# A change to a kernel

A Trainium2 kernel in Tile. Each change is traced through the code before it is run; then its result is given, and at the end why.

## The inputs

From the reference program:

~~~python
D_MODEL = 1024
BATCH = 1
SEQ = 256
DEPTH = 2
ATTN_HEADS = 8
ATTN_HEAD_DIM = 128
ATTN_WIDTH = ATTN_HEADS * ATTN_HEAD_DIM
MOBA_BLOCK = 256
MOBA_TOPK = 3
MOBA_QUERY_BLOCK = 32
SSM_HEADS = 16
SSM_HEAD_DIM = 64
SSM_WIDTH = SSM_HEADS * SSM_HEAD_DIM
SSM_GROUPS = 2
SSM_STATE = 128
SSM_CONV = 4
SSM_CHUNK = 128
SSM_CONV_CH = SSM_WIDTH + 2 * SSM_GROUPS * SSM_STATE
SGU_GROUPS = 8
SGU_GROUP_DIM = 128
SGU_WIDTH = SGU_GROUPS * SGU_GROUP_DIM
SGU_CHUNK = 128
N_BRANCHES = 3
FFN_HIDDEN = 2816
NORM_EPS = 1e-6
IN_SIZES = (ATTN_WIDTH, ATTN_WIDTH, ATTN_WIDTH, SSM_WIDTH, SSM_CONV_CH, SSM_HEADS,
            SGU_WIDTH, SGU_WIDTH, N_BRANCHES * D_MODEL)
IN_COLS = sum(IN_SIZES)
kernel_name = "hybrid_moba_ssd_gmlp_macaron_block"
F32 = jnp.float32
_drawn_inputs = setup_inputs
def setup_inputs(seed: int = 0) -> dict:
    key = jax.random.key(seed)
    ks = jax.random.split(key, 32)
    L = DEPTH
    def nrm(k, shape, scale):
        return jax.random.normal(k, shape, F32) * scale
    def gain(k, shape):
        return 1.0 + 0.05 * jax.random.normal(k, shape, F32)
    dt0 = jnp.exp(jax.random.uniform(ks[9], (L, SSM_HEADS), F32)
                  * (jnp.log(0.1) - jnp.log(0.001)) + jnp.log(0.001))
    return {
        "x": jax.random.normal(ks[0], (BATCH, SEQ, D_MODEL), F32),
        "ffn1_pre_g": gain(ks[1], (L, D_MODEL)),
        "ffn1_w_gu": nrm(ks[2], (L, D_MODEL, 2 * FFN_HIDDEN), D_MODEL ** -0.5),
        "ffn1_w_down": nrm(ks[3], (L, FFN_HIDDEN, D_MODEL), FFN_HIDDEN ** -0.5),
        "ffn1_post_g": gain(ks[4], (L, D_MODEL)),
        "mix_pre_g": gain(ks[5], (L, D_MODEL)),
        "w_in": nrm(ks[6], (L, D_MODEL, IN_COLS), D_MODEL ** -0.5),
        "conv_w": nrm(ks[7], (L, SSM_CONV, SSM_CONV_CH), SSM_CONV ** -0.5),
        "conv_b": nrm(ks[8], (L, SSM_CONV_CH), 0.02),
        "dt_bias": dt0 + jnp.log(-jnp.expm1(-dt0)),
        "a_log": jnp.log(jax.random.uniform(ks[10], (L, SSM_HEADS), F32, 1.0, 16.0)),
        "d_skip": gain(ks[11], (L, SSM_HEADS)),
        "ssm_norm_g": gain(ks[12], (L, SSM_WIDTH)),
        "sgu_ln_g": gain(ks[13], (L, SGU_WIDTH)),
        "sgu_ln_b": nrm(ks[14], (L, SGU_WIDTH), 0.02),
        "sgu_w": nrm(ks[15], (L, SGU_GROUPS, SGU_CHUNK, SGU_CHUNK), SGU_CHUNK ** -0.5),
        "sgu_b": gain(ks[16], (L, SGU_GROUPS, SGU_CHUNK)),
        "p_attn": nrm(ks[17], (L, ATTN_WIDTH, D_MODEL), ATTN_WIDTH ** -0.5),
        "p_ssm": nrm(ks[18], (L, SSM_WIDTH, D_MODEL), SSM_WIDTH ** -0.5),
        "p_sgu": nrm(ks[19], (L, SGU_WIDTH, D_MODEL), SGU_WIDTH ** -0.5),
        "w_out": nrm(ks[20], (L, D_MODEL, D_MODEL), D_MODEL ** -0.5),
        "mix_post_g": gain(ks[21], (L, D_MODEL)),
        "ffn2_pre_g": gain(ks[22], (L, D_MODEL)),
        "ffn2_w_gu": nrm(ks[23], (L, D_MODEL, 2 * FFN_HIDDEN), D_MODEL ** -0.5),
        "ffn2_w_down": nrm(ks[24], (L, FFN_HIDDEN, D_MODEL), FFN_HIDDEN ** -0.5),
        "ffn2_post_g": gain(ks[25], (L, D_MODEL)),
    }
def setup_inputs(seed=0):
    import zlib
    import numpy as np
    out = dict(_drawn_inputs(seed))
    spreads = {}
    factors = {'conv_b': 2.718, 'sgu_ln_g': 3.265, 'sgu_ln_b': 8.0}
    for name, (base, spread) in spreads.items():
        noise = np.random.default_rng([zlib.crc32(name.encode()), seed]).standard_normal(out[name].shape)
        drawn = base * np.exp(spread * noise) if base else spread * noise
        out[name] = __import__('jax').numpy.asarray(drawn.astype(out[name].dtype))
    for name, factor in factors.items():
        out[name] = (out[name] * factor).astype(out[name].dtype)
    return out
~~~

## The kernel

This version passes the check below. Parts that the changes do not touch are left out, as marked.

~~~python
from contextlib import ExitStack
import numpy as np
import concourse.bass as bass
import concourse.tile as tile
from concourse import mybir
from concourse._compat import with_exitstack
F32 = mybir.dt.float32
F32R = mybir.dt.float32r
AF = mybir.ActivationFunctionType
ALU = mybir.AluOpType
AX = mybir.AxisListType
P = 128
L = 2
S = 256
NT = S // P
D = 1024
KD = D // P
FF = 2816
KF = FF // P
NH = 8
HD = 128
SH = 16
SP = 64
SG = 2
CT = 12
EPS = 1e-6
NEG = -1e30
C_GELU = 0.7978845608028654
A_GELU = 0.044715
FCH = [512] * 5 + [256]
C_ID, C_TRI, C_MASK, C_D0, C_D1, C_N = 0, 128, 256, 384, 512, 768
G_F1, G_MX, G_F2, G_SSM, G_CW, G_CB, G_SB, G_N = 0, 8, 16, 24, 32, 80, 92, 100
RAW, SPLIT, HOLD = 4, 8, 8
B4, B2 = 23, 6
@with_exitstack
def trunk(ctx, tc, a):
    nc = tc.nc
    V, A, G, T = nc.vector, nc.scalar, nc.gpsimd, nc.tensor
    cst = ctx.enter_context(tc.tile_pool(name="cst", bufs=1))
    ring = ctx.enter_context(tc.tile_pool(name="ring", bufs=1))
    big = ctx.enter_context(tc.tile_pool(name="big", bufs=1))
    sm = ctx.enter_context(tc.tile_pool(name="sm", bufs=2))
    psum = ctx.enter_context(tc.tile_pool(name="psum", bufs=1, space=bass.MemoryType.PSUM))
    ctx.enter_context(tc.manual_schedule())
    def b4(name, shape=(P, 1024), dt=F32):
        return big.tile(list(shape), dt, name=name, tag="b4", bufs=B4)
    def b2(name, shape=(P, 512), dt=F32):
        return big.tile(list(shape), dt, name=name, tag="b2", bufs=B2)
    def acc(name):
        return psum.tile([P, 1024], F32, name=name, tag="acc", bufs=3)
    def tr(name):
        return psum.tile([P, 512], F32, name=name, tag="tr", bufs=2)
    def small(name, n, dt=F32, bufs=2):
        return sm.tile([P, n], dt, name=name, tag=name, bufs=bufs)
    h = []
    for t in range(NT):
        ht = cst.tile([P, D], F32, name=f"h{t}")
        nc.sync.dma_start(ht, a["x"][t * P:(t + 1) * P, :])
        h.append(ht)
    con = cst.tile([P, C_N], F32, name="con")
    nc.scalar.dma_start(con, a["con"])
    ident, tri, mask = (con[:, o:o + P] for o in (C_ID, C_TRI, C_MASK))
    alibi = [con[:, C_D0:C_D1], con[:, C_D1:C_N]]
    par = cst.tile([P, L, G_N], F32, name="par")
    nc.gpsimd.dma_start(par, a["par"].rearrange("l p g -> p l g"))
    hpar = cst.tile([P, L, 3, SH], F32, name="hpar")
    nc.gpsimd.dma_start(hpar, bass.AP(tensor=a["hpar"].tensor, offset=a["hpar"].offset,
                                      ap=[[0, P], [1, L * 3 * SH]]))
    ones = cst.tile([P, P], F32, name="ones")
    G.memset(ones, 1.0)
    nhalf = cst.tile([P, 1], F32, name="nhalf")
    G.memset(nhalf, -0.5)
    trir = cst.tile([P, P], F32R, name="trir")
    def row(name, l, width=D):
        t = b4(f"row_{name}{l}")
        src = a[name]
        nc.gpsimd.dma_start(t[:, :width], bass.AP(tensor=src.tensor, offset=src.offset + l * width,
                                                  ap=[[0, P], [1, width]]))
        return t
    tasks = []
    def spawn(g, wait=0):
        e = [g, wait, False]
        tasks.append(e)
        return e
    def step(e):
        try:
            e[1] = next(e[0]) or 0
        except StopIteration:
            e[2] = True
            tasks.remove(e)
    def tick():
        for e in list(tasks):
            if e[2]:
                continue
            if e[1] > 0:
                e[1] -= 1
            else:
                step(e)
    def finish(*es):
        while any(not e[2] for e in es):
            for e in list(tasks):
                if not e[2]:
                    step(e)
# ... lines 104 to 115 left out
    NB = len(blocks)
    raws, parts = {}, {}
    todo = []
    def load(i):
        if i < NB:
            raws[i] = ring.tile([P, 1024], F32, name="raw", tag="raw", bufs=RAW)
            nc.sync.dma_start(raws[i], blocks[i])
    def split(i):
        if i >= NB:
            return
        hi = ring.tile([P, 1024], F32R, name="whi", tag="whi", bufs=SPLIT)
        lo = ring.tile([P, 1024], F32R, name="wlo", tag="wlo", bufs=SPLIT)
        w = raws.pop(i)
        A.copy(hi, w)
        V.tensor_tensor(lo, w, hi.bitcast(F32), op=ALU.subtract)
        parts[i] = (hi, lo)
        load(i + RAW)
    def done(i):
        del parts[i]
        todo.append(i + SPLIT)
    def pump():
        tick()
        while todo:
            split(todo.pop(0))
    pos = [0]
    def unit(i, t, items, xh, xl, dst):
        hi, lo = parts[i]
        for k, off, n, key, first, last in items:
            o = dst(key, t)[:, :n]
            T.matmul(o, xh(k, t), hi[:, off:off + n], start=first, stop=False)
            T.matmul(o, xh(k, t), lo[:, off:off + n], start=False, stop=False)
            T.matmul(o, xl(k, t), hi[:, off:off + n], start=False, stop=last)
    def gemm(items, xh, xl, dst, staggered=False, between=None):
        i0 = pos[0]
        pos[0] += len(items)
        if staggered:
            for t in range(NT):
                for j, it in enumerate(items):
                    unit(i0 + j, t, it, xh, xl, dst)
                    if t == NT - 1:
                        done(i0 + j)
                    if between is not None and j == len(items) - 1:
                        between(t)
                    pump()
        else:
            for j, it in enumerate(items):
                for t in range(NT):
                    unit(i0 + j, t, it, xh, xl, dst)
                    if t == NT - 1:
                        done(i0 + j)
                    pump()
    def chunk(key, kt=KD, n=512):
        per = 1024 // n
        return [[(b * per + j, j * n, n, key, b * per + j == 0, b * per + j == kt - 1) for j in range(per)]
                for b in range(kt // per)]
    def rsqrt(ss, name, scale, eps=EPS, coef=None):
        v = small(name + "v", ss.shape[1])
        G.tensor_scalar(v, ss, scale, eps, op0=ALU.mult, op1=ALU.add)
        r = small(name, ss.shape[1], bufs=4)
        G.tensor_tensor(r, v, nhalf.to_broadcast([P, ss.shape[1]]) if ss.shape[1] > 1 else nhalf, op=ALU.pow)
        if coef is not None:
            G.tensor_scalar(r, r, coef, 0.0, op0=ALU.mult, op1=ALU.add)
        return r
    def sumsq(src, name):
        ss = small(name, 1, bufs=4)
        junk = b4("junk")
        A.activation(junk, src, AF.Square, accum_out=ss)
        return ss
    def to_parts(src, hi, lo, gcol=None, scale=None):
        for q in range(2):
            ps = tr("xtr")
            for j in range(4):
                k = q * 4 + j
                T.transpose(ps[:, j * P:(j + 1) * P], src[:, k * P:(k + 1) * P], ident)
            if gcol is None:
                o_h, o_l = (x[:, q * 4:q * 4 + 4, :] for x in (hi, lo))
                p3 = ps.rearrange("p (k t) -> p k t", k=4)
                if scale is None:
                    A.copy(o_h, p3)
                    V.tensor_tensor(o_l, p3, o_h.bitcast(F32), op=ALU.subtract)
                else:
                    A.activation(o_h, p3, AF.Copy, scale=scale)
                    V.scalar_tensor_tensor(o_l, p3, scale, o_h.bitcast(F32), op0=ALU.mult, op1=ALU.subtract)
            else:
                for j in range(4):
                    k = q * 4 + j
                    A.activation(hi[:, k, :], ps[:, j * P:(j + 1) * P], AF.Copy, scale=gcol[:, k:k + 1])
                    V.scalar_tensor_tensor(lo[:, k, :], ps[:, j * P:(j + 1) * P], gcol[:, k:k + 1],
                                           hi[:, k, :].bitcast(F32), op0=ALU.mult, op1=ALU.subtract)
            yield 0
    class XT:
        def __init__(self, name):
            self.hi, self.lo = {}, {}
            self.name = name
        def new(self, t):
            self.hi[t] = b4(f"{self.name}h{t}", (P, KD, P), F32R)
            self.lo[t] = b4(f"{self.name}l{t}", (P, KD, P), F32R)
            return self.hi[t], self.lo[t]
        def h(self, k, t):
            return self.hi[t][:, k, :]
        def l(self, k, t):
            return self.lo[t][:, k, :]
    def pre(t, x, r2, gcol):
        yield from to_parts(h[t], *x.new(t), gcol=gcol)
        r2[t] = rsqrt(sumsq(h[t], "s2"), "r2", 1.0 / D)
    def post(t, ps, grow, coef, x, r2, gcol, out=None):
        r = rsqrt(sumsq(ps, "s1"), "r1", 1.0 / D, coef=None if coef == 1.0 else coef)
        for q in range(2):
            c = slice(q * 512, q * 512 + 512)
            tmp = b2("ptmp")
            V.scalar_tensor_tensor(tmp, ps[:, c], r, grow[:, c], op0=ALU.mult, op1=ALU.mult)
            V.tensor_tensor(h[t][:, c], h[t][:, c], tmp, op=ALU.add)
            if out is not None:
                nc.sync.dma_start(out[t * P:(t + 1) * P, c], h[t][:, c])
        if out is None:
            yield 3
            yield from pre(t, x, r2, gcol)
    def ffn(l, x, r2, grow, nxt):
        hT = {}
        def evac(c, t, ps, w):
            s = b2("silu")
            A.activation(s[:, :w], ps[:, :w], AF.Silu, scale=r2[t])
            hh = b2("hh")
            V.scalar_tensor_tensor(hh[:, :w], ps[:, 512:512 + w], r2[t], s[:, :w], op0=ALU.mult, op1=ALU.mult)
            yield 2
            n = w // P
            pt = tr("htr")
            for j in range(n):
                T.transpose(pt[:, j * P:(j + 1) * P], hh[:, j * P:(j + 1) * P], ident)
            if c not in hT:
                hT[c] = (b4("hTh", (P, NT, 4, P), F32R), b4("hTl", (P, NT, 4, P), F32R))
            hi, lo = (z[:, t, :n, :] for z in hT[c])
            p3 = pt[:, :w].rearrange("p (k t) -> p k t", k=n)
            A.copy(hi, p3)
            V.tensor_tensor(lo, p3, hi.bitcast(F32), op=ALU.subtract)
        es = []
        for c, w in enumerate(FCH):
            slots = {}
            def dst(key, t):
                if t not in slots:
                    slots[t] = acc("gu")
                return slots[t][:, 512 * key:512 * key + 512]
            items = chunk(0, n=w) + chunk(1, n=w)
            if c == 0:
                gemm(items, x.h, x.l, dst, staggered=True,
                     between=lambda t: es.append(spawn(evac(c, t, slots[t], w))))
            else:
                gemm(items, x.h, x.l, dst)
                for t in range(NT):
                    es.append(spawn(evac(c, t, slots[t], w)))
        dn = {}
        def dst(key, t):
            if t not in dn:
                dn[t] = acc("dn")
            return dn[t][:, 512 * key:512 * key + 512]
        items = [[(k, 512 * j, 512, j, k == 0, k == KF - 1) for j in range(2)] for k in range(KF)]
        hx = lambda i: (lambda k, t: hT[k // 4][i][:, t, k % 4, :])
        gemm(items[:KF - HOLD], hx(0), hx(1), dst)
        finish(*es)
        tail = []
        gemm(items[KF - HOLD:], hx(0), hx(1), dst, staggered=True,
             between=lambda t: tail.append(spawn(nxt(t, dn[t]))))
        return tail
    def mixer(l, x, r2, nxt):
        pl = par[:, l, :]
        def project(name, n=512, staggered=False, nch=1):
            slots = {}
            def dst(key, t):
                if key not in slots:
                    slots[key] = acc(name)
                return slots[key][:, 512 * t:512 * t + 512]
            items = []
            for c in range(nch):
                items += chunk(c)
            gemm(items, x.h, x.l, dst, staggered=staggered)
            return [slots[c] for c in range(nch)]
        halfr, rq = {}, {}
        def factors():
            for t in range(NT):
                halfr[t] = small("halfr", 1, bufs=4)
                G.tensor_scalar(halfr[t], r2[t], 0.5, 0.0, op0=ALU.mult, op1=ALU.add)
                rq[t] = small("rq", 1, bufs=4)
                G.tensor_scalar(rq[t], r2[t], float(HD) ** -0.5, 0.0, op0=ALU.mult, op1=ALU.add)
        def tokens(ps, scales, name):
            out = []
            for t in range(NT):
                o = b2(name)
                A.activation(o, ps[:, 512 * t:512 * t + 512], AF.Copy, scale=scales[t])
                out.append(o)
            return out
        def transposed(toks, place, eng):
            for t in range(NT):
                ps = tr("ctr")
                for j in range(4):
                    T.transpose(ps[:, j * P:(j + 1) * P], toks[t][:, j * P:(j + 1) * P], ident)
                p3 = ps.rearrange("p (k t) -> p k t", k=4)
                if eng == "a":
                    A.copy(place(t), p3)
                else:
                    V.tensor_copy(place(t), p3)
                yield 0
# ... lines 317 to 319 left out
        def conv(c, ps):
            toks = tokens(ps, r2, "xtok")
            xpad = b4("xpad", (P, 4, 260))
            G.memset(xpad[:, :, 0:3], 0.0)
            yield 2
            yield from transposed(toks, lambda t: xpad[:, :, 3 + t * P:3 + (t + 1) * P], "a")
            o = b4("conv", (P, 4, S))
            for j in range(4):
                ct = 4 * c + j
                w = lambda k: pl[:, G_CW + 4 * ct + k:G_CW + 4 * ct + k + 1]
                V.tensor_scalar(o[:, j, :], xpad[:, j, 3:3 + S], w(3), pl[:, G_CB + ct:G_CB + ct + 1],
                                op0=ALU.mult, op1=ALU.add)
                for k in range(3):
                    V.scalar_tensor_tensor(o[:, j, :], xpad[:, j, k:k + S], w(k), o[:, j, :],
                                           op0=ALU.mult, op1=ALU.add)
                yield 0
            oT = b4("convs", (P, 4, S))
            A.activation(oT, o, AF.Silu)
            yield 2
            if c < 2:
                for t in range(NT):
                    if t not in xs:
                        xs[t] = b4(f"xs{t}")
                    pt = tr("xstr")
                    for j in range(4):
                        T.transpose(pt[:, j * P:(j + 1) * P], oT[:, j, t * P:(t + 1) * P], ident)
                    A.copy(xs[t][:, 512 * c:512 * c + 512], pt)
                    yield 0
            else:
                bc["T"] = oT
                pt = tr("btr")
                for g in range(SG):
                    T.transpose(pt[:, g * P:(g + 1) * P], oT[:, g, 0:P], ident)
                bc["b"] = b2("btok", (P, SG * P))
                A.copy(bc["b"], pt[:, :SG * P])
        def dt_project():
            raw = small("dtraw", KD * SH, bufs=1)
            nc.gpsimd.dma_start(raw, a["wdt"][l])
            hi, lo = small("dthi", KD * SH, F32R, 1), small("dtlo", KD * SH, F32R, 1)
            V.tensor_copy(hi, raw)
            V.tensor_tensor(lo, raw, hi.bitcast(F32), op=ALU.subtract)
            return hi, lo
# ... lines 362 to 418 left out
        zs = {}
        def z_evac(c, ps):
            for t in range(NT):
                if t not in zs:
                    zs[t] = b4(f"zs{t}")
                A.activation(zs[t][:, 512 * c:512 * c + 512], ps[:, 512 * t:512 * t + 512], AF.Silu,
                             scale=r2[t])
            yield 0
        h3 = lambda q, n=SH: q.rearrange("p (h e) -> p h e", h=n)
        def ssd(ysx, rs):
            bT = lambda g, t: bc["T"][:, g, t * P:(t + 1) * P]
# ... lines 430 to 467 left out
            for t in range(NT):
                for g in range(SG):
# ... lines 470 to 487 left out
                    if t == 1:
                        po = tr("yo")
                        T.matmul(po, cT(g, 1), state[:, c], start=True, stop=True)
                        tmp = b2("yo")
                        V.tensor_tensor(h3(tmp, 8), h3(po, 8),
                                        st["eac"][:, 8 * g:8 * g + 8, None].to_broadcast([P, 8, SP]), op=ALU.mult)
                        V.tensor_tensor(y[t][:, c], y[t][:, c], tmp, op=ALU.add)
                    V.tensor_tensor(y[t][:, c], y[t][:, c], zs[t][:, c], op=ALU.mult)
                rs[t] = rsqrt(sumsq(y[t], "sy"), "rs", 1.0 / D, coef=0.5)
                yield 3
                yield from to_parts(y[t], *ysx.new(t), gcol=pl[:, G_SSM:G_SSM + 8])
        qk = {}
        def qk_evac(which, c, ps):
            toks = tokens(ps, rq if which == "q" else r2, "qtok")
            o = b4(f"{which}T", (P, 4, S))
            qk[which, c] = o
            yield 2
            yield from transposed(toks, lambda t: o[:, :, t * P:(t + 1) * P], "v")
        vv = {}
        def v_evac(c, ps):
            for t in range(NT):
                if t not in vv:
                    vv[t] = b4(f"v{t}")
                A.activation(vv[t][:, 512 * c:512 * c + 512], ps[:, 512 * t:512 * t + 512], AF.Copy, scale=r2[t])
            yield 0
        def attention(yax):
            for t in range(NT):
                n = (t + 1) * P
                per = 512 // n
# ... lines 517 to 565 left out
        def gelu_evac(store, name, c, ps):
            for t in range(NT):
                if t not in store:
                    store[t] = b4(f"{name}{t}")
                p1 = ps[:, 512 * t:512 * t + 512]
                xx = b2("gx")
                A.activation(xx, p1, AF.Copy, scale=r2[t])
                x2 = b2("gx2")
                A.activation(x2, p1, AF.Square, scale=r2[t])
                V.scalar_tensor_tensor(x2, x2, 1.0 / A_GELU, xx, op0=ALU.add, op1=ALU.mult)
                A.activation(x2, x2, AF.Tanh, scale=C_GELU * A_GELU)
                V.scalar_tensor_tensor(store[t][:, 512 * c:512 * c + 512], x2, 1.0, xx, op0=ALU.add, op1=ALU.mult)
                yield 0
        def sgu(ycx):
            lng, lnb = row("sgu_ln_g", l), row("sgu_ln_b", l)
            ws = b4("wsp", (P, 8, P))
            nc.gpsimd.dma_start(ws, a["sgw"][l].rearrange("g j i -> j g i"))
            G.tensor_tensor(ws, ws, tri[:, None, :].to_broadcast([P, 8, P]), op=ALU.mult)
            for t in range(NT):
                bs = small("bs", 12)
                for q in range(2):
                    V.bn_stats(bs[:, 6 * q:6 * q + 6], vg[t][:, 512 * q:512 * q + 512])
                mv = small("mv", 2)
                V.bn_aggr(mv, bs)
                rv = rsqrt(mv[:, 1:2], "rv", 1.0, eps=4 * EPS)
                V.scalar_tensor_tensor(vg[t], vg[t], mv[:, 0:1], lng, op0=ALU.subtract, op1=ALU.mult)
                V.scalar_tensor_tensor(vg[t], vg[t], rv, lnb, op0=ALU.mult, op1=ALU.add)
                yield 3
                for q in range(2):
                    ps = tr("sv")
                    for j in range(4):
                        g = 4 * q + j
                        T.matmul(ps[:, j * P:(j + 1) * P], ws[:, g, :], vg[t][:, g * P:(g + 1) * P],
                                 start=True, stop=True)
                    for j in range(4):
                        g = 4 * q + j
                        o = uu[t][:, g * P:(g + 1) * P]
                        V.scalar_tensor_tensor(o, ps[:, j * P:(j + 1) * P], pl[:, G_SB + g:G_SB + g + 1], o,
                                               op0=ALU.add, op1=ALU.mult)
                    yield 0
                yield 2
                yield from to_parts(uu[t], *ycx.new(t), scale=0.5)
        merged = {}
        def gate_evac(store, c, ps, rs):
            for t in range(NT):
                g = b2("gate")
                A.activation(g, ps[:, 512 * t:512 * t + 512], AF.Tanh, scale=halfr[t])
                V.tensor_scalar(g, g, 1.0, 0.5 if rs is None else rs[t], op0=ALU.add, op1=ALU.mult)
                store[c, t] = g
            yield 0
        def merge(t, ps, store, first, then=None):
            if first:
                merged[t] = b4(f"merged{t}")
            for c in range(2):
                o = merged[t][:, 512 * c:512 * c + 512]
                p1 = ps[:, 512 * c:512 * c + 512]
                if first:
                    V.tensor_tensor(o, p1, store[c, t], op=ALU.mult)
                else:
                    g = store[c, t]
                    V.tensor_tensor(g, p1, g, op=ALU.mult)
                    V.tensor_tensor(o, o, g, op=ALU.add)
            yield 0
            if then is not None:
                yield 2
                yield from to_parts(merged[t], *then.new(t))
        def branch(bx, rs, need, first=False, then=None):
            store = {}
            es = []
            for c in range(2):
                [ps] = project("gate")
                es.append(spawn(gate_evac(store, c, ps, rs)))
            finish(*need)
            finish(*es)
            slots = {}
            def dst(key, t):
                if t not in slots:
                    slots[t] = acc("br")
                return slots[t][:, 512 * key:512 * key + 512]
            out = []
            gemm(chunk(0) + chunk(1), bx.h, bx.l, dst, staggered=True,
                 between=lambda t: out.append(spawn(merge(t, slots[t], store, first, then))))
            return out
        wdt = dt_project()
        ysx, yax, ycx, mx = XT("ys"), XT("ya"), XT("yc"), XT("mg")
        rs = {}
        cv = []
        for c, ps in enumerate(project("xbc", staggered=True, nch=2)):
            cv.append(spawn(conv(c, ps)))
        factors()
        cv.append(spawn(conv(2, project("xbc")[0])))
        ze = [spawn(z_evac(c, project("z")[0])) for c in range(2)]
        finish(*cv)
        dte = spawn(dt_task(wdt))
        at = [spawn(qk_evac("q", 0, project("q")[0]))]
        finish(dte, *ze)
        ss = spawn(ssd(ysx, rs))
# ... lines 663 to 669 left out
        att = spawn(attention(yax))
# ... lines 671 to 673 left out
        for c in range(2):
            gl.append(spawn(gelu_evac(uu, "u", c, project("u")[0])))
        b0 = branch(ysx, rs, [ss, *gl], first=True)
        sg = spawn(sgu(ycx))
        b1 = branch(yax, None, [att, *b0])
        b2_ = branch(ycx, None, [sg, *b1], then=mx)
        dn = {}
        def dst(key, t):
            if t not in dn:
                dn[t] = acc("wo")
            return dn[t][:, 512 * key:512 * key + 512]
        tail = []
        ready = {"t": -1}
        def mh(k, t):
            if t > ready["t"]:
                finish(b2_[t])
                ready["t"] = t
            return mx.h(k, t)
        gemm(chunk(0) + chunk(1), mh, mx.l, dst, staggered=True,
             between=lambda t: tail.append(spawn(nxt(t, dn[t]))))
        return tail
    for i in range(RAW):
        load(i)
    x, r2 = XT("x"), {}
    first = [spawn(pre(t, x, r2, par[:, 0, G_F1:G_F1 + 8])) for t in range(NT)]
    V.tensor_copy(trir, tri)
    finish(first[0])
    for i in range(SPLIT):
        split(i)
        if i == 2:
            finish(first[1])
    for l in range(L):
        def stage(name, coef, gpre, l=l):
            nx, nr = XT("x"), {}
            grow = row(name, l)
            out = a["out"] if gpre is None else None
            return nx, nr, lambda t, ps: post(t, ps, grow, coef, nx, nr, gpre, out)
        def run(sub, x, r2, nxt):
            tail = sub(x, r2, nxt)
            return tail
        nx, nr, nxt = stage("ffn1_post_g", 0.5, par[:, l, G_MX:G_MX + 8])
        tail = ffn(l, x, r2, None, nxt)
        wait = gate_on(tail, finish)
        x, r2 = guarded(nx, wait), nr
        nx, nr, nxt = stage("mix_post_g", 1.0, par[:, l, G_F2:G_F2 + 8])
        tail = mixer(l, x, r2, nxt)
        wait = gate_on(tail, finish)
        x, r2 = guarded(nx, wait), nr
        last = l == L - 1
        nx, nr, nxt = stage("ffn2_post_g", 0.5, None if last else par[:, l + 1, G_F1:G_F1 + 8])
        tail = ffn(l, x, r2, None, nxt)
        if last:
            finish(*tail)
        else:
            wait = gate_on(tail, finish)
            x, r2 = guarded(nx, wait), nr
def gate_on(tail, finish):
    seen = set()
    def wait(t):
        if t not in seen:
            finish(tail[t])
            seen.add(t)
    return wait
class guarded:
    def __init__(self, x, wait):
        self.x, self.wait = x, wait
    def h(self, k, t):
        self.wait(t)
        return self.x.h(k, t)
    def l(self, k, t):
        return self.x.l(k, t)
def _chunks(w, n=512):
    lay, k, cols = w.shape
    per = 1024 // n
    v = w.reshape(lay, k // (per * P), per, P, cols // n, n).transpose(0, 4, 1, 3, 2, 5)
    return v.reshape(lay, cols // n, k // (per * P), P, 1024)
def _gated(w):
    parts = []
    c0 = 0
    for n in FCH:
        for half in (0, FF):
            parts.append(_chunks(w[:, :, half + c0:half + c0 + n], n)[:, 0])
        c0 += n
    return np.ascontiguousarray(np.concatenate(parts, axis=1))
def _constants():
    i = np.arange(P)
    con = np.zeros((P, C_N), np.float32)
# ... lines 761 to 771 left out
    q, k, v, z, xbc, dt, u, vg, g0, g1, g2 = (w[:, :, s:e] for s, e in zip(cut[:-1], cut[1:]))
    order = [xbc, z, q, k, v, vg, u, g1, f["p_ssm"], g0, f["p_attn"], g2, f["p_sgu"], f["w_out"]]
    mix = [_chunks(m).reshape(L, -1, P, 1024) for m in order]
    col = lambda m: m.reshape(L, -1, P).transpose(0, 2, 1)
    par = np.concatenate(
        [col(f["ffn1_pre_g"]), col(f["mix_pre_g"]), col(f["ffn2_pre_g"]), col(f["ssm_norm_g"]),
         f["conv_w"].reshape(L, 4, CT, P).transpose(0, 3, 2, 1).reshape(L, P, 48),
         col(f["conv_b"]), f["sgu_b"].transpose(0, 2, 1)], axis=2)
# ... lines 780 to 797 left out
def kernel(**inputs):
# ... lines 799 to 802 left out
    for name, v in _arrays(inputs).items():
        v = np.ascontiguousarray(v)
        arrays[f"in_{name}"] = v
        a[name] = nc.dram_tensor(f"in_{name}", v.shape, mybir.dt.from_np(v.dtype), kind="ExternalInput").ap()
    a["out"] = nc.dram_tensor("out_0", (S, D), F32, kind="ExternalOutput").ap()
# ... lines 808 to 812 left out
~~~

## The check

Each version is built for the chip and then run in the instruction-level simulator with its race detector on. The run must end, and the outputs must be finite and agree with the reference within bounds. A version can fail by a data race, a semaphore race, a deadlock, NaN or inf, wrong values, a read of memory that it has not written, or a refusal by the build. The simulator fills memory that was never written with NaN and refuses most reads of bytes that still belong to an earlier tile. Tile gives a tile its slot at its first write; tiles of one tag take their slots in the order in which the code first writes them, while other ready work may be reordered; a deadlock over slots is found when the kernel is built.

## Change 1, to the kernel above

~~~diff
--- before.py
+++ after.py
@@ -5,6 +5,7 @@
 from concourse import mybir
 from concourse._compat import with_exitstack
 F32 = mybir.dt.float32
+BF16 = mybir.dt.bfloat16
 F32R = mybir.dt.float32r
 AF = mybir.ActivationFunctionType
 ALU = mybir.AluOpType
@@ -30,8 +31,8 @@
 FCH = [512] * 5 + [256]
 C_ID, C_TRI, C_MASK, C_D0, C_D1, C_N = 0, 128, 256, 384, 512, 768
 G_F1, G_MX, G_F2, G_SSM, G_CW, G_CB, G_SB, G_N = 0, 8, 16, 24, 32, 80, 92, 100
-RAW, SPLIT, HOLD = 4, 8, 8
-B4, B2 = 23, 6
+RAW, SPLIT, HOLD, LEAD = 4, 10, 6, 2
+B4, B2 = 18, 8
 @with_exitstack
 def trunk(ctx, tc, a):
     nc = tc.nc
@@ -47,7 +48,14 @@
     def b2(name, shape=(P, 512), dt=F32):
         return big.tile(list(shape), dt, name=name, tag="b2", bufs=B2)
     def acc(name):
-        return psum.tile([P, 1024], F32, name=name, tag="acc", bufs=3)
+        return psum.tile([P, 512], F32, name=name, tag="acc", bufs=6)
+    def accs(name):
+        slots = {}
+        def dst(key, t):
+            if (key, t) not in slots:
+                slots[key, t] = acc(name)
+            return slots[key, t]
+        return slots, dst
     def tr(name):
         return psum.tile([P, 512], F32, name=name, tag="tr", bufs=2)
     def small(name, n, dt=F32, bufs=2):
@@ -145,40 +153,43 @@
             T.matmul(o, xh(k, t), hi[:, off:off + n], start=first, stop=False)
             T.matmul(o, xh(k, t), lo[:, off:off + n], start=False, stop=False)
             T.matmul(o, xl(k, t), hi[:, off:off + n], start=False, stop=last)
-    def gemm(items, xh, xl, dst, staggered=False, between=None):
+    def gemm(items, xh, xl, dst, head=0, tail=0, on_done=None):
+        n = len(items)
         i0 = pos[0]
-        pos[0] += len(items)
-        if staggered:
-            for t in range(NT):
-                for j, it in enumerate(items):
-                    unit(i0 + j, t, it, xh, xl, dst)
-                    if t == NT - 1:
-                        done(i0 + j)
-                    if between is not None and j == len(items) - 1:
-                        between(t)
-                    pump()
-        else:
-            for j, it in enumerate(items):
-                for t in range(NT):
-                    unit(i0 + j, t, it, xh, xl, dst)
-                    if t == NT - 1:
-                        done(i0 + j)
-                    pump()
+        pos[0] += n
+        order = [(j, t, items[j]) for j in range(head, n - tail) for t in range(NT)]
+        def by_tile(lo, hi):
+            keys = sorted({it[3] for j in range(lo, hi) for it in items[j]})
+            parts_ = [(j, t, [it for it in items[j] if it[3] == key])
+                      for t in range(NT) for key in keys for j in range(lo, hi)]
+            return [p for p in parts_ if p[2]]
+        order = by_tile(0, head) + order + by_tile(n - tail, n)
+        final = {j: n_ for n_, (j, _, _) in enumerate(order)}
+        for n_, (j, t, part) in enumerate(order):
+            unit(i0 + j, t, part, xh, xl, dst)
+            if final[j] == n_:
+                done(i0 + j)
+            if on_done is not None:
+                for it in part:
+                    if it[5]:
+                        on_done(it[3], t)
+            pump()
     def chunk(key, kt=KD, n=512):
         per = 1024 // n
         return [[(b * per + j, j * n, n, key, b * per + j == 0, b * per + j == kt - 1) for j in range(per)]
                 for b in range(kt // per)]
-    def rsqrt(ss, name, scale, eps=EPS, coef=None):
-        v = small(name + "v", ss.shape[1])
-        G.tensor_scalar(v, ss, scale, eps, op0=ALU.mult, op1=ALU.add)
-        r = small(name, ss.shape[1], bufs=4)
-        G.tensor_tensor(r, v, nhalf.to_broadcast([P, ss.shape[1]]) if ss.shape[1] > 1 else nhalf, op=ALU.pow)
-        if coef is not None:
-            G.tensor_scalar(r, r, coef, 0.0, op0=ALU.mult, op1=ALU.add)
+    def rsqrt(ss, name, scale, eps=EPS, coef=1.0):
+        ss = list(ss)
+        v = small(name + "v", 1)
+        G.tensor_scalar(v, ss[0], scale / coef ** 2, eps / coef ** 2, op0=ALU.mult, op1=ALU.add)
+        if len(ss) > 1:
+            G.tensor_scalar(v, ss[1], scale / coef ** 2, v, op0=ALU.mult, op1=ALU.add)
+        r = small(name, 1, bufs=4)
+        G.tensor_tensor(r, v, nhalf, op=ALU.pow)
         return r
     def sumsq(src, name):
-        ss = small(name, 1, bufs=4)
-        junk = b4("junk")
+        ss = small(name, 1, bufs=6)
+        junk = b2("junk", (P, src.shape[-1]), BF16)
         A.activation(junk, src, AF.Square, accum_out=ss)
         return ss
     def to_parts(src, hi, lo, gcol=None, scale=None):
@@ -197,11 +208,12 @@
                     A.activation(o_h, p3, AF.Copy, scale=scale)
                     V.scalar_tensor_tensor(o_l, p3, scale, o_h.bitcast(F32), op0=ALU.mult, op1=ALU.subtract)
             else:
-                for j in range(4):
-                    k = q * 4 + j
-                    A.activation(hi[:, k, :], ps[:, j * P:(j + 1) * P], AF.Copy, scale=gcol[:, k:k + 1])
-                    V.scalar_tensor_tensor(lo[:, k, :], ps[:, j * P:(j + 1) * P], gcol[:, k:k + 1],
-                                           hi[:, k, :].bitcast(F32), op0=ALU.mult, op1=ALU.subtract)
+                o_h, o_l = (x[:, q * 4:q * 4 + 4, :] for x in (hi, lo))
+                xg = b2("xg", (P, 4, P))
+                V.tensor_tensor(xg, ps.rearrange("p (k t) -> p k t", k=4),
+                                gcol[:, q * 4:q * 4 + 4, None].to_broadcast([P, 4, P]), op=ALU.mult)
+                A.copy(o_h, xg)
+                V.tensor_tensor(o_l, xg, o_h.bitcast(F32), op=ALU.subtract)
             yield 0
     class XT:
         def __init__(self, name):
@@ -217,26 +229,42 @@
             return self.lo[t][:, k, :]
     def pre(t, x, r2, gcol):
         yield from to_parts(h[t], *x.new(t), gcol=gcol)
-        r2[t] = rsqrt(sumsq(h[t], "s2"), "r2", 1.0 / D)
-    def post(t, ps, grow, coef, x, r2, gcol, out=None):
-        r = rsqrt(sumsq(ps, "s1"), "r1", 1.0 / D, coef=None if coef == 1.0 else coef)
-        for q in range(2):
-            c = slice(q * 512, q * 512 + 512)
-            tmp = b2("ptmp")
-            V.scalar_tensor_tensor(tmp, ps[:, c], r, grow[:, c], op0=ALU.mult, op1=ALU.mult)
-            V.tensor_tensor(h[t][:, c], h[t][:, c], tmp, op=ALU.add)
-            if out is not None:
-                nc.sync.dma_start(out[t * P:(t + 1) * P, c], h[t][:, c])
-        if out is None:
-            yield 3
-            yield from pre(t, x, r2, gcol)
-    def ffn(l, x, r2, grow, nxt):
+        r2[t] = rsqrt([sumsq(h[t], "s2")], "r2", 1.0 / D)
+    class After:
+        def __init__(self, slots, nxt):
+            self.slots, self.nxt, self.ready, self.tasks = slots, nxt, set(), {}
+        def __call__(self, key, t):
+            self.ready.add((key, t))
+            if t not in self.tasks:
+                self.tasks[t] = spawn(self.run(t, *self.nxt))
+        def run(self, t, grow, coef, x, r2, gcol, out):
+            ss, pg = [], []
+            for q in range(2):
+                while (q, t) not in self.ready:
+                    yield 0
+                ss.append(sumsq(self.slots[q, t], "s1"))
+                g = b2("pg")
+                V.tensor_tensor(g, self.slots[q, t], grow[:, q * 512:q * 512 + 512], op=ALU.mult)
+                pg.append(g)
+            r = rsqrt(ss, "r1", 1.0 / D, coef=coef)
+            for q in range(2):
+                c = slice(q * 512, q * 512 + 512)
+                V.scalar_tensor_tensor(h[t][:, c], pg[q], r, h[t][:, c], op0=ALU.mult, op1=ALU.add)
+                if out is not None:
+                    nc.sync.dma_start(out[t * P:(t + 1) * P, c], h[t][:, c])
+            if out is None:
+                yield LEAD
+                yield from pre(t, x, r2, gcol)
+    def ffn(x, r2, nxt):
         hT = {}
-        def evac(c, t, ps, w):
+        es = {}
+        def evac(c, t, g, u, w):
             s = b2("silu")
-            A.activation(s[:, :w], ps[:, :w], AF.Silu, scale=r2[t])
+            A.activation(s[:, :w], g[:, :w], AF.Silu, scale=r2[t])
+            while u() is None:
+                yield 0
             hh = b2("hh")
-            V.scalar_tensor_tensor(hh[:, :w], ps[:, 512:512 + w], r2[t], s[:, :w], op0=ALU.mult, op1=ALU.mult)
+            V.scalar_tensor_tensor(hh[:, :w], u()[:, :w], r2[t], s[:, :w], op0=ALU.mult, op1=ALU.mult)
             yield 2
             n = w // P
             pt = tr("htr")
@@ -248,47 +276,36 @@
             p3 = pt[:, :w].rearrange("p (k t) -> p k t", k=n)
             A.copy(hi, p3)
             V.tensor_tensor(lo, p3, hi.bitcast(F32), op=ALU.subtract)
-        es = []
+        def gated(c, w):
+            slots, dst = accs("gu")
+            full = {}
+            def on_done(key, t):
+                if key == 0:
+                    es[c, t] = spawn(evac(c, t, slots[0, t], lambda: full.get(t), w))
+                else:
+                    full[t] = slots[1, t]
+            gemm(chunk(0, n=w) + chunk(1, n=w), x.h, x.l, dst, head=HOLD if c == 0 else 0, on_done=on_done)
         for c, w in enumerate(FCH):
-            slots = {}
-            def dst(key, t):
-                if t not in slots:
-                    slots[t] = acc("gu")
-                return slots[t][:, 512 * key:512 * key + 512]
-            items = chunk(0, n=w) + chunk(1, n=w)
-            if c == 0:
-                gemm(items, x.h, x.l, dst, staggered=True,
-                     between=lambda t: es.append(spawn(evac(c, t, slots[t], w))))
-            else:
-                gemm(items, x.h, x.l, dst)
-                for t in range(NT):
-                    es.append(spawn(evac(c, t, slots[t], w)))
-        dn = {}
-        def dst(key, t):
-            if t not in dn:
-                dn[t] = acc("dn")
-            return dn[t][:, 512 * key:512 * key + 512]
+            gated(c, w)
         items = [[(k, 512 * j, 512, j, k == 0, k == KF - 1) for j in range(2)] for k in range(KF)]
-        hx = lambda i: (lambda k, t: hT[k // 4][i][:, t, k % 4, :])
-        gemm(items[:KF - HOLD], hx(0), hx(1), dst)
-        finish(*es)
-        tail = []
-        gemm(items[KF - HOLD:], hx(0), hx(1), dst, staggered=True,
-             between=lambda t: tail.append(spawn(nxt(t, dn[t]))))
-        return tail
+        def hx(i):
+            def get(k, t):
+                finish(es[k // 4, t])
+                return hT[k // 4][i][:, t, k % 4, :]
+            return get
+        slots, dst = accs("dn")
+        after = After(slots, nxt)
+        gemm(items, hx(0), hx(1), dst, tail=HOLD, on_done=after)
+        return after.tasks
     def mixer(l, x, r2, nxt):
         pl = par[:, l, :]
-        def project(name, n=512, staggered=False, nch=1):
-            slots = {}
-            def dst(key, t):
-                if key not in slots:
-                    slots[key] = acc(name)
-                return slots[key][:, 512 * t:512 * t + 512]
+        def project(name, head=0, nch=1):
+            slots, dst = accs(name)
             items = []
             for c in range(nch):
                 items += chunk(c)
-            gemm(items, x.h, x.l, dst, staggered=staggered)
-            return [slots[c] for c in range(nch)]
+            gemm(items, x.h, x.l, dst, head=head)
+            return [[slots[c, t] for t in range(NT)] for c in range(nch)]
         halfr, rq = {}, {}
         def factors():
             for t in range(NT):
@@ -300,7 +317,7 @@
             out = []
             for t in range(NT):
                 o = b2(name)
-                A.activation(o, ps[:, 512 * t:512 * t + 512], AF.Copy, scale=scales[t])
+                A.activation(o, ps[t], AF.Copy, scale=scales[t])
                 out.append(o)
             return out
         def transposed(toks, place, eng):
@@ -421,7 +438,7 @@
             for t in range(NT):
                 if t not in zs:
                     zs[t] = b4(f"zs{t}")
-                A.activation(zs[t][:, 512 * c:512 * c + 512], ps[:, 512 * t:512 * t + 512], AF.Silu,
+                A.activation(zs[t][:, 512 * c:512 * c + 512], ps[t], AF.Silu,
                              scale=r2[t])
             yield 0
         h3 = lambda q, n=SH: q.rearrange("p (h e) -> p h e", h=n)
@@ -493,7 +510,7 @@
                                         st["eac"][:, 8 * g:8 * g + 8, None].to_broadcast([P, 8, SP]), op=ALU.mult)
                         V.tensor_tensor(y[t][:, c], y[t][:, c], tmp, op=ALU.add)
                     V.tensor_tensor(y[t][:, c], y[t][:, c], zs[t][:, c], op=ALU.mult)
-                rs[t] = rsqrt(sumsq(y[t], "sy"), "rs", 1.0 / D, coef=0.5)
+                rs[t] = rsqrt([sumsq(y[t], "sy")], "rs", 1.0 / D, coef=0.5)
                 yield 3
                 yield from to_parts(y[t], *ysx.new(t), gcol=pl[:, G_SSM:G_SSM + 8])
         qk = {}
@@ -508,7 +525,7 @@
             for t in range(NT):
                 if t not in vv:
                     vv[t] = b4(f"v{t}")
-                A.activation(vv[t][:, 512 * c:512 * c + 512], ps[:, 512 * t:512 * t + 512], AF.Copy, scale=r2[t])
+                A.activation(vv[t][:, 512 * c:512 * c + 512], ps[t], AF.Copy, scale=r2[t])
             yield 0
         def attention(yax):
             for t in range(NT):
@@ -567,7 +584,7 @@
             for t in range(NT):
                 if t not in store:
                     store[t] = b4(f"{name}{t}")
-                p1 = ps[:, 512 * t:512 * t + 512]
+                p1 = ps[t]
                 xx = b2("gx")
                 A.activation(xx, p1, AF.Copy, scale=r2[t])
                 x2 = b2("gx2")
@@ -587,7 +604,7 @@
                     V.bn_stats(bs[:, 6 * q:6 * q + 6], vg[t][:, 512 * q:512 * q + 512])
                 mv = small("mv", 2)
                 V.bn_aggr(mv, bs)
-                rv = rsqrt(mv[:, 1:2], "rv", 1.0, eps=4 * EPS)
+                rv = rsqrt([mv[:, 1:2]], "rv", 1.0, eps=4 * EPS)
                 V.scalar_tensor_tensor(vg[t], vg[t], mv[:, 0:1], lng, op0=ALU.subtract, op1=ALU.mult)
                 V.scalar_tensor_tensor(vg[t], vg[t], rv, lnb, op0=ALU.mult, op1=ALU.add)
                 yield 3
@@ -609,16 +626,18 @@
         def gate_evac(store, c, ps, rs):
             for t in range(NT):
                 g = b2("gate")
-                A.activation(g, ps[:, 512 * t:512 * t + 512], AF.Tanh, scale=halfr[t])
+                A.activation(g, ps[t], AF.Tanh, scale=halfr[t])
                 V.tensor_scalar(g, g, 1.0, 0.5 if rs is None else rs[t], op0=ALU.add, op1=ALU.mult)
                 store[c, t] = g
             yield 0
-        def merge(t, ps, store, first, then=None):
+        def merge(t, slots, ready, store, first, then=None):
             if first:
                 merged[t] = b4(f"merged{t}")
             for c in range(2):
+                while (c, t) not in ready:
+                    yield 0
                 o = merged[t][:, 512 * c:512 * c + 512]
-                p1 = ps[:, 512 * c:512 * c + 512]
+                p1 = slots[c, t]
                 if first:
                     V.tensor_tensor(o, p1, store[c, t], op=ALU.mult)
                 else:
@@ -637,20 +656,19 @@
                 es.append(spawn(gate_evac(store, c, ps, rs)))
             finish(*need)
             finish(*es)
-            slots = {}
-            def dst(key, t):
-                if t not in slots:
-                    slots[t] = acc("br")
-                return slots[t][:, 512 * key:512 * key + 512]
-            out = []
-            gemm(chunk(0) + chunk(1), bx.h, bx.l, dst, staggered=True,
-                 between=lambda t: out.append(spawn(merge(t, slots[t], store, first, then))))
+            slots, dst = accs("br")
+            ready, out = set(), {}
+            def on_done(key, t):
+                ready.add((key, t))
+                if t not in out:
+                    out[t] = spawn(merge(t, slots, ready, store, first, then))
+            gemm(chunk(0) + chunk(1), bx.h, bx.l, dst, tail=8 if then is not None else 0, on_done=on_done)
             return out
         wdt = dt_project()
         ysx, yax, ycx, mx = XT("ys"), XT("ya"), XT("yc"), XT("mg")
         rs = {}
         cv = []
-        for c, ps in enumerate(project("xbc", staggered=True, nch=2)):
+        for c, ps in enumerate(project("xbc", head=HOLD, nch=2)):
             cv.append(spawn(conv(c, ps)))
         factors()
         cv.append(spawn(conv(2, project("xbc")[0])))
@@ -675,23 +693,18 @@
             gl.append(spawn(gelu_evac(uu, "u", c, project("u")[0])))
         b0 = branch(ysx, rs, [ss, *gl], first=True)
         sg = spawn(sgu(ycx))
-        b1 = branch(yax, None, [att, *b0])
-        b2_ = branch(ycx, None, [sg, *b1], then=mx)
-        dn = {}
-        def dst(key, t):
-            if t not in dn:
-                dn[t] = acc("wo")
-            return dn[t][:, 512 * key:512 * key + 512]
-        tail = []
-        ready = {"t": -1}
+        b1 = branch(yax, None, [att, *b0.values()])
+        b2_ = branch(ycx, None, [sg, *b1.values()], then=mx)
+        ready = set()
         def mh(k, t):
-            if t > ready["t"]:
+            if t not in ready:
                 finish(b2_[t])
-                ready["t"] = t
+                ready.add(t)
             return mx.h(k, t)
-        gemm(chunk(0) + chunk(1), mh, mx.l, dst, staggered=True,
-             between=lambda t: tail.append(spawn(nxt(t, dn[t]))))
-        return tail
+        slots, dst = accs("wo")
+        after = After(slots, nxt)
+        gemm(chunk(0) + chunk(1), mh, mx.l, dst, head=8, on_done=after)
+        return after.tasks
     for i in range(RAW):
         load(i)
     x, r2 = XT("x"), {}
@@ -705,28 +718,20 @@
     for l in range(L):
         def stage(name, coef, gpre, l=l):
             nx, nr = XT("x"), {}
-            grow = row(name, l)
-            out = a["out"] if gpre is None else None
-            return nx, nr, lambda t, ps: post(t, ps, grow, coef, nx, nr, gpre, out)
-        def run(sub, x, r2, nxt):
-            tail = sub(x, r2, nxt)
-            return tail
+            return nx, nr, (row(name, l), coef, nx, nr, gpre, a["out"] if gpre is None else None)
         nx, nr, nxt = stage("ffn1_post_g", 0.5, par[:, l, G_MX:G_MX + 8])
-        tail = ffn(l, x, r2, None, nxt)
-        wait = gate_on(tail, finish)
-        x, r2 = guarded(nx, wait), nr
+        tail = ffn(x, r2, nxt)
+        x, r2 = guarded(nx, gate_on(tail, finish)), nr
         nx, nr, nxt = stage("mix_post_g", 1.0, par[:, l, G_F2:G_F2 + 8])
         tail = mixer(l, x, r2, nxt)
-        wait = gate_on(tail, finish)
-        x, r2 = guarded(nx, wait), nr
+        x, r2 = guarded(nx, gate_on(tail, finish)), nr
         last = l == L - 1
         nx, nr, nxt = stage("ffn2_post_g", 0.5, None if last else par[:, l + 1, G_F1:G_F1 + 8])
-        tail = ffn(l, x, r2, None, nxt)
+        tail = ffn(x, r2, nxt)
         if last:
-            finish(*tail)
+            finish(*tail.values())
         else:
-            wait = gate_on(tail, finish)
-            x, r2 = guarded(nx, wait), nr
+            x, r2 = guarded(nx, gate_on(tail, finish)), nr
 def gate_on(tail, finish):
     seen = set()
     def wait(t):
~~~

### Trace

1. Diff, in order.
- Constants: `SPLIT` 8→10, `HOLD` 8→6, `LEAD`=2, `B4` 23→18, `B2` 6→8; `BF16` added.
- `acc` becomes one bank with 6 bufs; `accs` keys tiles by (key, t).
- `gemm` gets `head`, `tail`, `by_tile`, `on_done`.
- `rsqrt` takes a list and folds `coef`; `sumsq` moves junk to tag b2 as bf16, accumulator bufs 6.
- `to_parts` gains `xg` (b2).
- `After` replaces `post`; ffn evacuation splits by gate and up half.
- `project`, the evacs, `merge` and `branch` use per-(key, t) banks.
- The stage loop passes tuples and task dicts.

2. PSUM space. Before: 3×2+2 = 8 banks. After: 6×1+2 = 8. Each chain now has its own bank, `start=first` for k=0. The Trainium skill's PSUM page says `first_mm` clears the whole bank's bits, so one chain per bank is safe. Closed by `tag="acc", bufs=6`.

3. SBUF space. raw 4×4 KiB, whi+wlo 2×10×4 = 80 KiB, b4 72, b2 16: 184 KiB. Before: 16+64+92+12 = 184. Only the tiny accumulators grow, so space fits.

4. Does `by_tile` cover each item once? xbc with `nch=2`: 8 items, head 6. t=0: key 0 items 0–3, key 1 items 4, 5; then t=1 the same; then items 6, 7 for both t. `first` falls on item 4 and `last` on item 7, in order. `final` calls `done` once per item, ascending: 0..5, 6, 7. At most 8 items are undone against 10 splits. Down projection: items 0..15 interleaved, then 16..21 by t and key; 6 undone. `wo` with head 8 and the last branch with tail 8: 8 undone. `raws.pop(i)` follows `load(i)` because splits stay ascending.

5. acc rotation. In ffn, key 0 ends, `on_done` spawns `evac` and `pump()` steps it at once, so Silu frees that bank before key 1 ends. Chunk c holds at most 4 banks, and c+1 begins in the other 2. xbc holds 4, and the next project writes one bank before both `conv` tasks run `tokens` in the tick. No cycle arises.

6. Late binding in `evac`: `gated(c, w)` makes `full` and `slots` per call, so lambdas are sound. `hx` finishes `es[k // 4, t]` before `hT` is looked up. `guarded` finishes `tail[t]`, so `r2[t]` exists before `evac` uses it.

7. `rsqrt` arithmetic. coef 0.5: v = (ss/D + eps)·4, and v^-0.5 is 0.5·rsqrt. Two sums: the second instruction adds `ss[1]*scale/coef²` onto `v`. `v` is a [P,1] SBUF pointer scalar, legal on that engine (no PSUM operand). The variance call passes `[mv[:, 1:2]]` with coef 1. Values agree.

8. `sumsq` junk: 1024 bf16 is 2048 bytes, a b2 slot; `accum_out` stays fp32. `xg` and `pg` each have one PSUM input, which VectorE allows. `pg*r + h` equals the former update. `nxt` has six fields matching `run`. b2 in `After`: two `pg` per t plus junk and `xg`, within 8.

9. b4 in ffn: x 4, row 1, `hT` 6×2 = 12, total 17 of 18. The next x tiles come after the old x is last read by the gated chunks, and early `hT` tiles are released during the down projection. Fits.

10. b4 in the mixer's first part: x 4 (kept until the last gate, g2), row 1, xs 2, zs 2, two or three convs at two tiles each. conv 0 and 1 run together for 4, conv 2 adds 2. About 15. Fits.

11. b4 around attention. Is 18 enough when `attention` overlaps the vg projection? Tiles live once ssd is over: x 4 (`branch` gates still read x), row 1, `ysx` 4 (read only by `p_ssm` in b0), `qk` 4, `vv` 2. That is 15. `attention` is `for t in range(NT)`, so queries, keys and values serve t=1 as well and stay. After t=0 it has written `yax` hi and lo: 17. The vg evacuation then writes `vg[0]` and `vg[1]`: 19, against 18. With `B4` = 23 this moment fitted, even with `uu` added (21).

12. If ssd were still running instead, would fewer be live? Then xs 2, bc["T"] 1 and zs 2 replace some of `ysx`, which is no smaller. The count does not improve.

13. Is the extra write only a delay? The slot it needs is freed by the last reads of `qk` and `vv`, in attention's t=1. If the vg write comes first on VectorE (`V.scalar_tensor_tensor(store[t]...`), attention's later VectorE work stands behind it in the order that `tc.manual_schedule()` fixes, and that work is needed before t=1 can end. Likewise, if vg fits first, the `yax` t=0 write stalls ScalarE or VectorE ahead of t=1. Each order is a cycle.

14. Does attention end before vg is written? One vg project is 4 items × 2 tiles = 8 ticks. Attention has two t, `per = 512 // n` giving 2 groups at t=0 and 4 at t=1, besides two yields per `to_parts`. Its body and lines 663–669 and 671–673 are left out, so the exact tick is unknown; the weight order puts vg after v and before u, and `att` is spawned just ahead. Ending the reads of `qk` within about 8 ticks appears unlikely unless the unseen body hardly yields.

15. Other tight points. b0 with tail 0 starts both `merge` tasks while `ysx` is read: x 4, row 1, `ysx` 4, `yax` 4, vg 2, uu 2, merged 2 = 19. Here the waited release is PE's remaining `p_ssm` units, whose splits precede the write, so that wait can end if attention is over. sgu: x 4, row 1, `yax` 4, vg[1], uu 2, merged 2, lng/lnb/ws 3 = 17, plus `ycx` 2 = 19; `uu[0]` is released by PE transposes using the second tr slot, so that also ends.

16. Weighing. Arithmetic, indices, PSUM and b2 hold. The reduction of `B4` by five, with only junk removed from the tag, leaves the attention–vg overlap one slot short, with the release behind the blocked write. The forecast is a slot deadlock found at build; the doubt is how often the unseen attention yields.

Verdict before the run: it deadlocks (chance of passing: 42 in 100).

### Result

The version deadlocked.

~~~text
DeadlockException: Deadlock detected!
Tile raw_3379 (needed by I-3380, InstDMACopy from kernel.py::130) is waiting for a slot of tag 'raw' (without tag= or offset=, a tile's tag is its name) of pool 'ring' (bufs=4); all of that tag's slots are held by raw_3269, raw_3294, raw_3312, raw_3336.
Tile yal0_3360 (needed by I-3367, InstTensorTensor from kernel.py::206) is waiting for a slot of tag 'b4' of pool 'big' (bufs=18); all of that tag's slots are held by kT_2717, kT_2860, qT_2418, qT_2589, row_mix_post_g0_1677, v0_3018, v1_3020, vg0_3236, vg1_3257, xh0_1570, xh1_1704, xl0_1571, xl1_1705, yah0_3359, ysh0_2737, ysh1_3059, ysl0_2738, ysl1_3060.
Tile qk_3402 (needed by I-3403, InstMatmult from kernel.py::542) is waiting for a slot of tag 'tr' of pool 'psum' (bufs=2); all of that tag's slots are held by xtr_3361, xtr_3387.
If the tiles on a line above must be live at the same time, raise bufs= for their tag or give some of them another tag.
  line 813, in kernel: with tile.TileContext(nc) as tc:
~~~

## Trying a fix

Step 11 found it: yal0_3360 lacks a `b4` slot, with all 18 held, among them vg0_3236 and vg1_3257. The raw_3379 and qk_3402 lines are likely its followers. A repair can supply slots inside the same SBUF; `SPLIT` 10 took 16 KiB, and only 8 splits are ever undone.

~~~diff
--- before.py
+++ after.py
@@ -32,6 +32,6 @@
 C_ID, C_TRI, C_MASK, C_D0, C_D1, C_N = 0, 128, 256, 384, 512, 768
 G_F1, G_MX, G_F2, G_SSM, G_CW, G_CB, G_SB, G_N = 0, 8, 16, 24, 32, 80, 92, 100
-RAW, SPLIT, HOLD, LEAD = 4, 10, 6, 2
-B4, B2 = 18, 8
+RAW, SPLIT, HOLD, LEAD = 4, 8, 6, 2
+B4, B2 = 22, 8
 @with_exitstack
 def trunk(ctx, tc, a):
~~~

Four slots let `yal0` be written and leave three more, likely enough for attention's t=1 output and both `uu` tiles. The large tags total 16+64+88+16 = 184 KiB, as before. Eight splits are exactly what head=8 and tail=8 need, since `done(i)` splits i+8. The remaining risk is a later peak in attention's left-out body above 22, or a `b2` or accumulator cycle that this stop hid. Chance of passing: 77 in 100.

The patched version passed the check.

The run confirms that 22 slots and `SPLIT` = 8 pass the check; it was not run on a chip. The patch cures the fault for the check and gives up the raise of `SPLIT`, two blocks of look-ahead. That all four slots are needed is unproven. "184 KiB, as before" is false: `xpad` makes a `b4` slot 4160 bytes, so the total is higher, and the patch adds 256 bytes a partition. The three spare slots rested on left-out attention lines. Attention's t=1 hi and lo and the two `uu` tiles are four tiles, so three slots hold them only if other tiles are released in between. The `qk_3402` line follows from the blocked write, but it is also a link of the cycle.

## Why change 1 failed

The rule that decides is that a tile takes its slot at its first write, which comes from the check's text. A write that finds no slot can only wait, and the wait ends only if the releasing reads do not stand behind it; in this kernel `tc.manual_schedule()` makes each engine issue its instructions in the order written. The message shows the link here: the `yal0` write is the VectorE instruction that reads an `xtr` tile, the two `xtr` tiles hold both `tr` slots, and `qk_3402`, a later attention product, waits for one of them. Attention therefore cannot reach the last reads that would release its `b4` inputs. Before the change `B4` = 23 protected the same writes.

On a chip. The build stops while the instructions are being ordered, so no program exists and nothing reaches a chip.

The trace in hindsight. The trace's forecast was right, and by the real cause. Steps 11 and 13 decided it: 19 tiles against 18 slots, with the release behind the blocked write.

Step 11 has the order false: "After t=0 it has written `yax` hi and lo: 17. The vg evacuation then writes". The vg tiles came first, and the lo tile was never written. Step 13's second case, "if vg fits first, the `yax` t=0 write stalls", is the one that happened.

Step 14 rested on the left-out attention body and a guess at its pace; the result settles that doubt. Step 12 also rested on left-out ssd lines. Step 15's two moments at 19 were not reached with 18 slots. Step 3 counts a b4 slot as 4 KiB, which is slightly low, so both of its totals of 184 KiB are a little short. Its conclusion that space fits stands, since the patched version takes 256 bytes more and passed.

To carry over. When a tag's `bufs` is cut, count its live tiles at each point where two tasks overlap, including both hi and lo outputs of the earlier iteration while a later iteration still needs the inputs. If the count exceeds the slots, check whether the releasing reads depend on the blocked write, through work queued behind it or through slots of another tag that it keeps held.
